# A change to a kernel

A Trainium2 kernel in raw Bass. Each change is traced through the code before it is run; then its result is given, and at the end why.

## The inputs

From the reference program:

~~~python
D_MODEL = 1024
BATCH = 1
SEQ = 256
DEPTH = 2
CTX_LEN = 256
GRID_W = 64
N_MOD = 9
NORM_EPS = 1e-6
D_FF = 2816
ATTN_HEADS = 8
ATTN_KV_HEADS = 2
ATTN_GROUP = ATTN_HEADS // ATTN_KV_HEADS
ATTN_HEAD_DIM = 128
WINDOW = 128
ATTN_BLOCK = 128
ROPE_THETA = 10000.0
GLA_HEADS = 4
GLA_KEY_DIM = 128
GLA_VALUE_DIM = 256
GLA_GATE_RANK = 16
GLA_GATE_TEMP = 16.0
GLA_CHUNK = 64
ATTN_Q_W = ATTN_HEADS * ATTN_HEAD_DIM
ATTN_KV_W = ATTN_KV_HEADS * ATTN_HEAD_DIM
GLA_K_W = GLA_HEADS * GLA_KEY_DIM
GLA_V_W = GLA_HEADS * GLA_VALUE_DIM
CTX_SIDE_COLS = (ATTN_KV_W, ATTN_KV_W, GLA_K_W, GLA_V_W, GLA_GATE_RANK, GLA_GATE_RANK)
QUERY_SIDE_COLS = (ATTN_Q_W, GLA_K_W, GLA_V_W, D_MODEL, D_MODEL)
N_CTX_SIDE = sum(CTX_SIDE_COLS)
IN_COLS = N_CTX_SIDE + sum(QUERY_SIDE_COLS)
kernel_name = 'hybrid_flow_backbone_block'
_drawn_inputs = setup_inputs
def setup_inputs(seed: int = 0) -> dict:
    key = jax.random.key(seed)
    ks = jax.random.split(key, 24)
    f32 = jnp.float32
    def nrm(k, shape, scale):
        return jax.random.normal(k, shape, f32) * scale
    return {
        'x': nrm(ks[0], (BATCH, SEQ, D_MODEL), 1.0),
        'c': nrm(ks[1], (BATCH, D_MODEL), 1.0),
        'ctx': nrm(ks[2], (BATCH, CTX_LEN, D_MODEL), 1.0),
        'c_ctx': nrm(ks[3], (D_MODEL,), 1.0),
        'w_mod': nrm(ks[4], (DEPTH, D_MODEL, N_MOD * D_MODEL), 0.5 * D_MODEL ** -0.5),
        'b_mod': nrm(ks[5], (DEPTH, N_MOD * D_MODEL), 0.02),
        'norm_w': 1.0 + nrm(ks[6], (DEPTH, 3, D_MODEL), 0.02),
        'ffn1_w13': nrm(ks[7], (DEPTH, D_MODEL, 2 * D_FF), D_MODEL ** -0.5),
        'ffn1_w2': nrm(ks[8], (DEPTH, D_FF, D_MODEL), D_FF ** -0.5),
        'ffn2_w13': nrm(ks[9], (DEPTH, D_MODEL, 2 * D_FF), D_MODEL ** -0.5),
        'ffn2_w2': nrm(ks[10], (DEPTH, D_FF, D_MODEL), D_FF ** -0.5),
        'w_in': nrm(ks[11], (DEPTH, D_MODEL, IN_COLS), D_MODEL ** -0.5),
        'q_norm_w': 1.0 + nrm(ks[12], (DEPTH, ATTN_HEAD_DIM), 0.02),
        'k_norm_w': 1.0 + nrm(ks[13], (DEPTH, ATTN_HEAD_DIM), 0.02),
        'attn_sink': nrm(ks[14], (DEPTH, ATTN_HEADS), 0.5),
        'gla_gate_w_fwd': nrm(ks[15], (DEPTH, GLA_GATE_RANK, GLA_K_W), GLA_GATE_RANK ** -0.5),
        'gla_gate_b_fwd': nrm(ks[16], (DEPTH, GLA_K_W), 0.1),
        'gla_gate_w_bwd': nrm(ks[17], (DEPTH, GLA_GATE_RANK, GLA_K_W), GLA_GATE_RANK ** -0.5),
        'gla_gate_b_bwd': nrm(ks[18], (DEPTH, GLA_K_W), 0.1),
        'gla_norm_w': 1.0 + nrm(ks[19], (DEPTH, GLA_VALUE_DIM), 0.02),
        'w_branch_attn': nrm(ks[20], (DEPTH, ATTN_Q_W, D_MODEL), ATTN_Q_W ** -0.5),
        'w_branch_gla': nrm(ks[21], (DEPTH, GLA_V_W, D_MODEL), GLA_V_W ** -0.5),
        'w_out': nrm(ks[22], (DEPTH, D_MODEL, D_MODEL), D_MODEL ** -0.5),
    }
def setup_inputs(seed=0):
    import zlib
    import numpy as np
    out = dict(_drawn_inputs(seed))
    spreads = {}
    factors = {'norm_w': 6.308,
     'q_norm_w': 8.0,
     'k_norm_w': 8.0,
     'attn_sink': 8.0,
     'gla_gate_w_fwd': 2.927,
     'gla_gate_b_fwd': 8.0,
     'gla_gate_w_bwd': 2.771,
     'gla_gate_b_bwd': 8.0,
     'gla_norm_w': 8.0}
    for name, (base, spread) in spreads.items():
        noise = np.random.default_rng([zlib.crc32(name.encode()), seed]).standard_normal(out[name].shape)
        drawn = base * np.exp(spread * noise) if base else spread * noise
        out[name] = jnp.asarray(drawn.astype(out[name].dtype))
    for name, factor in factors.items():
        out[name] = (out[name] * factor).astype(out[name].dtype)
    return out
~~~

## The kernel

This version passes the check below. Parts that the changes do not touch are left out, as marked.

~~~python
from contextlib import ExitStack
import numpy as np
import concourse.bass as bass
import concourse.mybir as mybir
F32 = mybir.dt.float32
F32R = mybir.dt.float32r
U8 = mybir.dt.uint8
ALU = mybir.AluOpType
ACT = mybir.ActivationFunctionType
AX = mybir.AxisListType
P = 128
D = 1024
LN_EXP = "natural_log_exp_and_others"
KT = D // P
S = 256
T2 = 2 * S
# ... lines 17 to 21 left out
FT = D_FF // P
GROUPS = FT // 2
HEADS = 8
KVH = 2
GRP = HEADS // KVH
SCALE = P ** -0.5
GH = 4
DV = 256
RANK = 16
TEMP = 16.0
UW = 256
UN = KT * UW
# ... lines 34 to 40 left out
MODS_IN_FFN = [(2, 6), (8, 4), (12, 5), (17, 1)]
LAST_MOD = MODS - 1
X_ONLY = N_MOD + 5
def schedule():
    start, n = {}, 0
    def take(name, count):
        nonlocal n
        start[name] = n
        n += count
    for l in range(DEPTH):
        for j in range(2):
# ... lines 52 to 59 left out
            take(("ffn_out", k), GROUPS)
# ... lines 61 to 68 left out
def mod_steps(k):
    first, count = MODS_IN_FFN[k]
    every = [(v, kt) for v in range(first, first + count) for kt in range(KT + (v < LAST_MOD))]
    steps, at = {}, 0
    for f, some in enumerate(MOD_STEPS[k]):
        steps[f] = every[at:at + some]
        at += some
# ... lines 76 to 80 left out
def hybrid_backbone(nc, a, out):
    ctx = ExitStack()
    with ctx:
        def sb(name, shape, dt=F32, stack=ctx):
            return stack.enter_context(nc.sbuf_tensor(name, shape, dt))
        def sem(name):
            return ctx.enter_context(nc.semaphore(name))
        PS = ctx.enter_context(nc.psum_tensor("PS", [P, 8, 512], F32))
        xT = sb("xT", [P, KT, T2])
        hH = sb("hH", [P, KT, T2], F32R)
        hL = sb("hL", [P, KT, T2], F32R)
        raw = sb("raw", [P, 2, UN])
        WH = sb("WH", [P, 2, UN], F32R)
        WL = sb("WL", [P, 2, UN], F32R)
# ... lines 95 to 104 left out
        swap = sb("swap", [P, P])
        ropeC = sb("ropeC", [P, S])
        ropeS = sb("ropeS", [P, S])
        amask = sb("amask", [P, 2, P])
# ... lines 109 to 115 stand in the diff
        mrow = sb("mrow", [P, MW // MOD_Q])
        rstd = sb("rstd", [P, T2])
        with ExitStack() as r:
            below_sq = sb("below_sq", [P, FT, T2], stack=r)
# ... lines 120 to 132 left out
        with ExitStack() as r:
            actH = sb("actH", [P, KT, T2], F32R, stack=r)
            actL = sb("actL", [P, KT, T2], F32R, stack=r)
            with ExitStack() as r2:
                kH = sb("kH", [P, KVH, T2], F32R, stack=r2)
                kL = sb("kL", [P, KVH, T2], F32R, stack=r2)
                vH = sb("vH", [P, NTB, UW], F32R, stack=r2)
                vL = sb("vL", [P, NTB, UW], F32R, stack=r2)
                prob = sb("prob", [P, GRP, T2], stack=r2)
                ptH = sb("ptH", [P, NTB, GRP * P], F32R, stack=r2)
                ptL = sb("ptL", [P, NTB, GRP * P], F32R, stack=r2)
                qsq = sb("qsq", [P, 2, T2], stack=r2)
# ... lines 145 to 150 stand in the diff
                    mpart = sb("mpart", [P, 2, T2], stack=r3)
                    below_mH = sb("below_mH", [P, 4, T2], stack=r3)
# ... lines 153 to 159 stand in the diff
                    b2 = sb("b2", [P, 2, T2], stack=r3)
                    dq = sb("dq", [P, 2, 2, T2], stack=r3)
                    A = mrow
                    khn = sb("khn", [P, 2, T2], stack=r3)
                    on = khn
                    st = sb("st", [P, 6, DV], stack=r3)
                    dec = sb("dec", [P, 2, NTB], stack=r3)
        const_in = sem("const_in")
        ones_in = sem("ones_in")
        mfirst_in = [[sem(f"mfirst_in{e}{i}") for i in range(KT)] for e in range(2)]
        x_in = sem("x_in")
        rows_in = sem("rows_in")
# ... lines 172 to 177 stand in the diff
        lo_ready = sem("lo_ready")
        half_done = sem("half_done")
        y_done = sem("y_done")
        out_half = sem("out_half")
# ... lines 182 to 220 left out
        hid_lo = sem("hid_lo")
# ... lines 222 to 258 left out
        lr_ready = sem("lr_ready")
# ... lines 260 to 262 left out
        lg_done = sem("lg_done")
# ... lines 264 to 296 left out
        def half(t, par, e, rows):
            if rows:
                return t[:, par, e * UN // 2:(e + 1) * UN // 2]
            return t[:, par, :].rearrange("p (k e c) -> p e k c", k=KT, e=2)[:, e]
# ... lines 301 to 315 left out
        SLOT = [None, (1, 0), (1, S), (0, 0), (0, S), (1, 0), (1, S), (0, S)]
        SLOT_FREE = [None, 0, 0, 1, 1, 2, 3, 5]
        def level_buf(l, i):
            if l == 0:
                return dq[:, i % 2, :, :]
            b, at = SLOT[i]
            return dq[:, b, :, at:at + S]
# ... lines 323 to 326 left out
        def spare(at):
            return below_sq[:, at:at + 4, S:T2]
        x_tok = [spare(4), spare(8)]
        gate_row, bias_row = spare(12), spare(16)
        def mod_buf(p):
            return mraw[:, 0, p % 2 * D:(p % 2 + 1) * D]
        gate = mraw[:].rearrange("p a b -> p (a b)").rearrange("p (k t) -> p k t", k=KT)
        GATE_STEPS = [[[(3, 0, KT)], [(4, 0, 4)], [(4, 4, KT)], [(5, 0, 3)], [(5, 3, KT)], [(6, 0, KT)], [(7, 0, KT)], []],
# ... lines 335 to 342 stand in the diff
            return mraw[:, 1, c * D:(c + 1) * D]
        ADDED = 6
        FULL = [KT, 0, 6, 0, 0, 0, 0]
        WAIT_C = [None, 4, 6, 4, 4, None]
# ... lines 347 to 366 left out
        PAIR_OF = {START[("ffn_in", k)] + f: (f % 2, GROUPS * k + f // 2 + 1) for k in range(2 * DEPTH) for f in range(FT)}
        block = ctx.enter_context(nc.Block())
        @block.sync
        def _(sp):
            sp.dma_start(rows[0:16, 2, :], a["cond_rows"]).then_inc(rows_in, 16)
            sp.dma_start(ident[:], a["c_ident"]).then_inc(ident_in, 16)
            sp.dma_start(xin[:, 0:2, :], a["x"][0].rearrange("(t p) d -> p t d", p=P)).then_inc(x_in, 16)
            sp.dma_start(xin[:, 2:4, :], a["ctx"][0].rearrange("(t p) d -> p t d", p=P)).then_inc(x_in, 16)
            def load(n, view, shape=KT):
                if n >= 2:
                    sp.wait_ge(lo_ready, 2 * n - 2)
                dst = raw[:, n % 2, :].rearrange("p (k c) -> p k c", k=shape)
                sp.dma_start(dst, view).then_inc(raw_in[n % 2], 16)
            def load_pair(n, f, view):
                if n >= 2:
                    sp.wait_ge(lo_ready, 2 * n - 2)
                dst = raw[:, n % 2, :].rearrange("p (k e c) -> p e k c", k=KT, e=2)
                sp.dma_start(dst[:, 0], view[:, :, f * P:(f + 1) * P]).then_inc(raw_in[n % 2], 16)
                sp.dma_start(dst[:, 1], view[:, :, D_FF + f * P:D_FF + (f + 1) * P]).then_inc(gate_in[f % 2], 16)
            def load_first(kt, part):
                src = a["w_mod"][0][kt * P:(kt + 1) * P, 0:MW].rearrange("p (v e c) -> p e v c", v=2, e=2)[:, part]
                sp.dma_start(first_view(kt, part), src).then_inc(mfirst_in[part][kt], 16)
            def load_mod(p):
                (l, j), kt = divmod(FIRST_MODS + p // KT, N_MOD), p % KT
                if p == KT * (MODS_IN_FFN[1][0] - FIRST_MODS):
                    sp.wait_ge(br_done, 2 * KT)
                if p == KT * (LAST_MOD - FIRST_MODS):
                    sp.wait_ge(br_done, 4 * KT)
                if p < 2:
                    sp.wait_ge(mod_mm, p + 1)
                else:
                    sp.wait_ge(mod_acc, 2 * (p - 1))
                sp.dma_start(mod_buf(p), a["w_mod"][l][kt * P:(kt + 1) * P, j * D:(j + 1) * D]).then_inc(mraw_in[p % 2], 16)
# ... lines 400 to 404 left out
                load_first(kt, 1)
            sp.dma_start(lmask_f[:], a["c_lmask"]).then_inc(lmask_in, 16)
            sp.dma_start(fold[:], a["c_fold"]).then_inc(fold_in, 16)
            sp.dma_start(negsink[:], a["attn_sink"].rearrange("l h -> (l h)").partition_broadcast(P)).then_inc(sink_in, 16)
# ... lines 409 to 419 stand in the diff
                    n = START[("attn_proj", l)]
# ... lines 421 to 430 stand in the diff
                    sp.wait_ge(lo_ready, 2 * n - 2)
                    sp.dma_start(low_rank(raw, n % 2), win_d[l][:, :, COL["lr"]:COL["lr"] + 2 * RANK]).then_inc(raw_in[n % 2], 16)
                    u = n + 1
                    for pr in range(2):
# ... lines 435 to 455 left out
                for f in range(FT + 2):
# ... lines 457 to 461 left out
                    if k == 3 and f == 3:
                        sp.wait_ge(m_ready, DEPTH * KT)
                        sp.dma_start(bias_row, a["b_mod"][DEPTH - 1][(N_MOD - 1) * D:N_MOD * D].rearrange("(q c) -> q c", q=4)
# ... lines 465 to 468 left out
                for g in range(2, GROUPS):
                    load(w2 + g, w2_d[k][:, 2 * g:2 * g + 2, :], 2)
            for b in range(4):
                tok, own = b // 2, slice(b % 2 * 512, (b % 2 + 1) * 512)
                sp.wait_ge(out_ready, b + 1)
                sp.dma_start(out[0][tok * P:(tok + 1) * P, own], xout[:, tok, own]).then_inc(out_in_dram, 16)
            sp.wait_ge(out_in_dram, 16 * 4)
        @block.gpsimd
# ... lines 477 to 483 stand in the diff
                pool.wait_ge(b_ready, q + 1)
                for d, at in ((0, P - 1), (1, 0)):
                    b = b2[:, d, :].rearrange("p (n m) -> p n m", m=P)
                    ins = nc.gpsimd.tensor_tensor(
                        dq[:, 0, d, :].rearrange("p (n m) -> p n m", m=P),
                        b[:, :, at:at + 1].to_broadcast([P, NTB, P]), b, ALU.subtract)
                ins.then_inc(lv_diff, 1)
                for v, m in enumerate(LEVELS):
# ... lines 492 to 500 left out
                    nc.gpsimd.tensor_tensor(ov[:, 0, :, 0, :], fm, bv[:, 0, :, 0, :], ALU.subtract)
                    nc.gpsimd.tensor_tensor(ov[:, 0, :, 1, :], bm, bv[:, 1, :, 1, :], ALU.subtract)
                    nc.gpsimd.tensor_tensor(ov[:, 1, :, 1, :], bv[:, 0, :, 1, :], fm, ALU.subtract)
                    nc.gpsimd.tensor_tensor(ov[:, 1, :, 0, :], bv[:, 1, :, 0, :], bm, ALU.subtract).then_inc(lv_diff, 1)
# ... lines 505 to 508 left out
                    if n > 1 or kt > 1:
                        pool.wait_ge(sq_add_c, adds_c(n) - ADDED + kt)
                    nc.gpsimd.tensor_tensor(sq[:, 0, S:T2], sq[:, 0, S:T2], sq[:, kt, S:T2], ALU.add).then_inc(sq_add_c, 1)
# ... lines 512 to 517 stand in the diff
        @block.scalar
        def _(act):
            act.dma_start(ones[:], a["c_ones"]).then_inc(ones_in, 16)
            act.dma_start(rows[0:72, 0, :], a["b_mod"][0].rearrange("(r p) -> r p", p=P)).then_inc(rows_in, 16)
            act.dma_start(rows[0:72, 1, :], a["b_mod"][1].rearrange("(r p) -> r p", p=P)).then_inc(rows_in, 16)
            act.dma_start(rows[0:48, 3, :], a["norm_w"].rearrange("l j (r p) -> (l j r) p", p=P)).then_inc(rows_in, 16)
            for at, name in ((Q_NORM, "q_norm_w"), (K_NORM, "k_norm_w"), (BIAS_F, "gla_gate_b_fwd"),
                             (BIAS_B, "gla_gate_b_bwd"), (GLA_NORM, "gla_norm_w")):
                src = a[name].rearrange("l (r p) -> (l r) p", p=P)
                act.dma_start(rows[64 + at:64 + at + src.shape[0], 3, :], src).then_inc(rows_in, 16)
            def prep(n, rows=False, only=None):
# ... lines 529 to 533 left out
                for e in range(2) if only is None else (only,):
                    if e and n in PAIR_OF:
                        f, count = PAIR_OF[n]
                        act.wait_ge(gate_in[f], 16 * count)
                    nc.scalar.copy(half(WH, n % 2, e, rows), half(raw, n % 2, e, rows)).then_inc(hi_ready, 1)
# ... lines 539 to 547 left out
            def norm(n):
# ... lines 549 to 568 left out
                def high(kt, c):
                    own = slice(c * S, (c + 1) * S)
                    shift = mod[:, (N_MOD * l + 3 * j) * KT + kt, c:c + 1]
                    if n == 0:
                        act.wait_ge(xn_done, first_at(kt, c))
                        nc.scalar.copy(hH[:, kt, own], sq[:, kt, own]).then_inc(h_hi, 1)
                        return
                    act.wait_ge(xn_done, norm_at(n, kt, c))
                    nc.scalar.activation(hH[:, kt, own], sq[:, kt, own], ACT.Identity, bias=shift).then_inc(h_hi, 1)
# ... lines 578 to 609 left out
            def ffn(k):
                T, g0 = tokens(k), GROUPS * k
                nc.scalar.preload_act_table(ACT.Silu)
                n = START[("ffn_in", k)]
                for i in range(GROUPS):
# ... lines 615 to 618 left out
                    if g:
                        act.wait_ge(hid_lo, g)
                    nc.scalar.activation(sg[:, 0, 0:T], PS[:, 0, 0:T], ACT.Silu).then_inc(silu_done, 1)
                    prep(u + 2, rows=i == GROUPS - 1)
                    if k == 3 and i in (1, 2):
                        act.wait_ge(out_t, i)
                        nc.scalar.copy(x_tok[i - 1], PS[:, 2 + 2 * i:4 + 2 * i, :].rearrange("p a (b c) -> p (a b) c", b=2)).then_inc(xtok_done, 1)
# ... lines 626 to 628 left out
                    nc.scalar.copy(hidH[:, 2 * i:2 * i + 2, 0:T], sg[:, :, 0:T]).then_inc(hid_hi, 1)
                n = START[("ffn_out", k)]
                for g in range(GROUPS):
                    prep(n + g + 1, rows=g < GROUPS - 1)
            def qk_tiles(l, j):
                return [(tile0 * l + 2 * (j - 1) + e, T2 if j == 1 else qtokens(l)) for e in range(2)]
            def attn_proj(l):
                n = START[("attn_proj", l)]
                act.wait_ge(half_done, 2 * (n + 1))
                for b in (0, 2):
                    nc.scalar.copy(vH[:, b:b + 2, :], PS[:, 2 * b:2 * b + 2, 0:UW]).then_inc(v_hi, 1)
# ... lines 640 to 654 left out
                def split(j):
                    for e, (t, T) in enumerate(qk_tiles(l, j)):
                        act.wait_ge(qk_rot, t + 1)
                        dst = kH[:, e, 0:T] if j == 1 else actH[:, 2 * (j - 2) + e, 0:T]
                        nc.scalar.copy(dst, qn[:, e, 0:T]).then_inc(qk_hi, 1)
# ... lines 660 to 675 left out
            def gate_copy(l, t, bank):
# ... lines 677 to 680 left out
                nc.scalar.copy(gate[:, t, 0:T], PS[:, bank, 0:T]).then_inc(ga_raw, 1)
# ... lines 682 to 692 left out
            def attention(l):
                A0, sets = set0[l], SETS[l]
                n = START[("gate_a", l)]
                def parts(i, blocks):
                    for b in blocks:
                        act.wait_ge(at_t, blocks0(l, i) + b + 1)
                        nc.scalar.copy(ptH[:, b, :], PS[:, 4 + b % 2, :]).then_inc(at_pth, 1)
                def result(i):
                    kv, qb = sets[i]
                    act.wait_ge(at_out, A0 + i + 1)
                    nc.scalar.copy(actH[:, GRP * kv:GRP * (kv + 1), qb * P:(qb + 1) * P],
                                   PS[:, 6, :].rearrange("p (g q) -> p g q", g=GRP)).then_inc(at_yh, 1)
                for i, (kv, qb) in enumerate(sets):
# ... lines 706 to 711 left out
                        gate_copy(l, t, 7)
                    if i + 1 < len(sets):
                        exps(l, i + 1)
                    for t in ended[-1:]:
# ... lines 716 to 727 stand in the diff
                nc.scalar.copy(low_rank(WH, n % 2), low_rank(raw, n % 2)).then_inc(hi_ready, 2)
            def sigmoids(l, first, raw_copies):
                T = qtokens(l)
# ... lines 731 to 734 left out
            def branch_g(l):
# ... lines 736 to 738 left out
                for i in range(4):
                    if i < 3:
                        prep(n + i + 2)
                    for kt in (2 * i, 2 * i + 1):
                        act.wait_ge(br_done, 2 * KT * l + KT + kt + 1)
                        nc.scalar.copy(mH[:, kt, 0:T], merged[:, kt, 0:T]).then_inc(m_hi, 1)
            def decay(l, h):
                q = GH * l + h
                act.wait_ge(lg_done, q + 1)
                if q:
                    act.wait_ge(lv_exp, 9 * q)
                for d, at in ((0, BIAS_F), (1, BIAS_B)):
                    act.wait_ge(lg_min, 2 * q + d + 1)
                    nc.scalar.activation(b2[:, d, :], PS[:, 4 + d, :], ACT.Abs, bias=vecT[:, at + GH * l + h:at + GH * l + h + 1]).then_inc(lg_abs, 1)
# ... lines 753 to 756 left out
            def gla_head(l, h, n):
                q, T = GH * l + h, qtokens(l)
                nb, c = T // P, 9 * (GH * l + h)
                pr = h % 2
                def yg_high(g):
                    for e in range(2):
                        act.wait_ge(yg_f, 2 * (GH * l + g) + e + 1)
                        nc.scalar.copy(actH[:, 2 * g + e, 0:T], sgr[:, g % 2, e, 0:T]).then_inc(yg_hi, 1)
# ... lines 765 to 774 left out
                def gate_g(j):
# ... lines 776 to 780 left out
                    nc.scalar.copy(gate[:, t, 0:T], PS[:, 2 + j % 2, 0:T]).then_inc(gg_raw, 1)
# ... lines 782 to 789 left out
                nc.scalar.copy(khn[:], PS[:, 6:8, :]).then_inc(kh_ready, 1)
# ... lines 791 to 793 left out
                nc.scalar.copy(gvn[:], PS[:, 0:2, :].rearrange("p a (b c) -> p (a b) c", c=DV)).then_inc(v_gla, 1)
# ... lines 795 to 824 left out
                if h < GH - 1:
# ... lines 826 to 831 left out
                if h < GH - 1:
# ... lines 833 to 837 left out
            def o_sq_base(l, h):
                return (GH * NTB + 2 * h) if l else NTB * h
            def gla(l):
# ... lines 841 to 843 left out
                for pr in range(2):
                    for z in range(2):
# ... lines 846 to 854 left out
                        if 2 * l + pr:
                            act.wait_ge(lv_prod, 9 * (GH * l + 2 * pr))
                            act.wait_ge(diag_mm, GH * l + 2 * pr)
# ... lines 858 to 882 left out
        def _(dve):
            def prep(n, rows=False, only=None):
                if n >= N_UNITS:
                    return
                for e in range(2) if only is None else (only,):
                    dve.wait_ge(hi_ready, 2 * n + e + 1)
                    nc.vector.tensor_tensor(half(WL, n % 2, e, rows), half(raw, n % 2, e, rows),
                                            half(WH, n % 2, e, rows).bitcast(F32), ALU.subtract).then_inc(lo_ready, 1)
# ... lines 891 to 944 left out
            def first_norm(c, part, also=None):
# ... lines 946 to 951 left out
                def low(kt):
                    dve.wait_ge(h_hi, first_at(kt, c))
                    nc.vector.tensor_tensor(hL[:, kt, own], sq[:, kt, own], hH[:, kt, own].bitcast(F32), ALU.subtract).then_inc(h_ready, 1)
# ... lines 955 to 1006 left out
            def norm(n):
# ... lines 1008 to 1014 left out
                def low(kt, c):
                    own = slice(c * S, (c + 1) * S)
                    dve.wait_ge(h_hi, norm_at(n, kt, c))
                    nc.vector.scalar_tensor_tensor(hL[:, kt, own], sq[:, kt, own], shift[:, kt, c:c + 1],
                                                   hH[:, kt, own].bitcast(F32), ALU.add, ALU.subtract).then_inc(h_ready, 1)
# ... lines 1020 to 1046 left out
            def residual(n, kt, c):
# ... lines 1048 to 1057 left out
                else:
                    k = 2 * (m // 3) + m % 3 // 2
                    at = kt if kt < FULL[n] else kt + c * (KT - FULL[n])
                    if (kt, c) == halves(n)[-1]:
                        dve.wait_ge(half_done, 2 * START[("ffn_out", k)] + 2 * GROUPS)
                    else:
                        dve.wait_ge(y_done, (2 * KT - FULL[1] - 1) * k + at + 1)
# ... lines 1065 to 1067 left out
            def add_squares(n, kt, c=None):
                at = (ADDED - 1) * (n - 1) + kt - 1
                a0, a1 = (0, T2) if c is None else (c * S, (c + 1) * S)
                dve.wait_ge(sq_done, half_at(n, kt, a1 // S - 1))
                if at:
                    dve.wait_ge(sq_add, at)
                nc.vector.tensor_tensor(sq[:, 0, a0:a1], sq[:, 0, a0:a1], sq[:, kt, a0:a1], ALU.add).then_inc(sq_add, 1)
            def ffn(k):
                T, g0 = tokens(k), GROUPS * k
# ... lines 1077 to 1092 left out
                for i in range(GROUPS):
# ... lines 1094 to 1099 left out
                    prep(u + 2, rows=i == GROUPS - 1)
# ... lines 1101 to 1106 left out
                    nc.vector.tensor_tensor(hidL[:, 2 * i:2 * i + 2, 0:T], sg[:, :, 0:T],
                                            hidH[:, 2 * i:2 * i + 2, 0:T].bitcast(F32), ALU.subtract).then_inc(hid_lo, 1)
                n, m = START[("ffn_out", k)], ffn_norm(k) + 1
                for g in range(GROUPS - 1):
# ... lines 1111 to 1115 left out
                for kt in range(KT):
                    residual(m, kt, 0)
                    if kt < 2:
                        prep(n + GROUPS, only=kt)
# ... lines 1120 to 1125 left out
            def attn_proj(l):
                n = START[("attn_proj", l)]
                for b in (0, 2):
                    dve.wait_ge(v_hi, 2 * l + b // 2 + 1)
                    nc.vector.tensor_tensor(vL[:, b:b + 2, :], PS[:, 2 * b:2 * b + 2, 0:UW], vH[:, b:b + 2, :].bitcast(F32),
                                            ALU.subtract).then_inc(v_ready, 1)
# ... lines 1132 to 1147 left out
                def low(j):
                    for e, (t, T) in enumerate(qk_tiles(l, j)):
# ... lines 1150 to 1152 left out
                        nc.vector.tensor_tensor(lo, qn[:, e, 0:T], hi.bitcast(F32), ALU.subtract).then_inc(qk_ready, 1)
# ... lines 1154 to 1169 left out
            def maxima(l, i):
                A0, (kv, qb) = set0[l], SETS[l][i]
                k0, nkb = keys(qb)
                for e in range(2):
# ... lines 1174 to 1181 left out
                    at = HEADS * l + GRP * kv + 2 * e
                    ns = negsink[:, at:at + 2]
                    nc.vector.scalar_tensor_tensor(small[:, 8 + 2 * e:10 + 2 * e], small[:, two], -SCALE, ns, ALU.mult, ALU.min).then_inc(at_negmax, 1)
                    dve.wait_ge(at_negmax, done + 1)
                    nc.vector.tensor_tensor(small[:, 12 + 2 * e:14 + 2 * e], small[:, 8 + 2 * e:10 + 2 * e], ns, ALU.subtract).then_inc(at_nm, 1)
# ... lines 1187 to 1201 left out
            def attention(l):
                A0, sets = set0[l], SETS[l]
                n = START[("gate_a", l)]
                def parts(i, blocks):
                    for b in blocks:
                        dve.wait_ge(at_pth, blocks0(l, i) + b + 1)
                        nc.vector.tensor_tensor(ptL[:, b, :], PS[:, 4 + b % 2, :], ptH[:, b, :].bitcast(F32), ALU.subtract).then_inc(at_ptl, 1)
                def result(i):
# ... lines 1210 to 1212 left out
                    nc.vector.tensor_tensor(actL[:, heads, cols], PS[:, 6, :].rearrange("p (g q) -> p g q", g=GRP),
                                            actH[:, heads, cols].bitcast(F32), ALU.subtract).then_inc(at_yl, 1)
                for i, (kv, qb) in enumerate(sets):
# ... lines 1216 to 1219 left out
                    if i + 1 < len(sets):
                        maxima(l, i + 1)
                    parts(i, range(2, nkb))
                    if i + 1 < len(sets):
# ... lines 1224 to 1236 stand in the diff
                n = START[("branch_g", l)]
                def low(kt):
                    dve.wait_ge(m_hi, KT * l + kt + 1)
                    nc.vector.tensor_tensor(mL[:, kt, 0:T], merged[:, kt, 0:T], mH[:, kt, 0:T].bitcast(F32), ALU.subtract).then_inc(m_ready, 1)
# ... lines 1241 to 1253 left out
            def decay_min(l, h):
                q = GH * l + h
                dve.wait_ge(lg_done, q + 1)
                for d, at in ((0, BIAS_F), (1, BIAS_B)):
                    nc.vector.tensor_scalar(dq[:, 0, d, :], PS[:, 4 + d, :], vecT[:, at + GH * l + h:at + GH * l + h + 1], 0.0,
                                            ALU.add, ALU.min).then_inc(lg_min, 1)
            def decay_sums(l, h):
                q = GH * l + h
                dve.wait_ge(lg_ln, q + 1)
                nc.vector.tensor_tensor(dq[:, 0, :, :], dq[:, 0, :, :], b2[:], ALU.subtract).then_inc(g_ready, 1)
# ... lines 1264 to 1270 left out
            def gla_head(l, h, n):
                q, T = GH * l + h, qtokens(l)
                nb, c = T // P, 9 * (GH * l + h)
# ... lines 1274 to 1353 left out
                def yg_low(g):
                    for e in range(2):
                        dve.wait_ge(yg_hi, 2 * (GH * l + g) + e + 1)
                        ins = nc.vector.tensor_tensor(actL[:, 2 * g + e, 0:T], sgr[:, g % 2, e, 0:T], actH[:, 2 * g + e, 0:T].bitcast(F32), ALU.subtract)
# ... lines 1358 to 1360 left out
                if h < GH - 1:
# ... lines 1362 to 1367 left out
                if h < GH - 1:
# ... lines 1369 to 1439 left out
        def _(pe):
            mm = nc.tensor.matmul
            def mm3(o, wh, wl, ah, al, start, stop, rest=False):
                mm(o, wh, ah, start=start, stop=False, skip_group_check=rest)
                mm(o, wh, al, start=False, stop=False, skip_group_check=rest)
                return mm(o, wl, ah, start=False, stop=stop, skip_group_check=rest)
            def weights(par):
                return (WH[:, par, :].rearrange("p (k c) -> p k c", k=KT), WL[:, par, :].rearrange("p (k c) -> p k c", k=KT))
            def unit_cols(n, bank, rh, rl, T, tiles=2, step=1, between=None):
                wh, wl = weights(n % 2)
# ... lines 1450 to 1459 left out
            def tile_cols(n, m, bank, rh, rl, T, k0=0, k1=KT):
                wh, wl = weights(n % 2)
# ... lines 1462 to 1468 left out
            def cols_step(n, kt, c, end, bank, step=1):
                wh, wl = weights(n % 2)
# ... lines 1471 to 1476 left out
            def rows_step(n, kt, c, end):
                wh, wl = weights(n % 2)
# ... lines 1479 to 1486 left out
            def first_two(norm, step, bank, way):
                n, cs = next_units(norm)[0], norm_tokens(norm) // S
                wh, wl = weights((n + 1) % 2)
# ... lines 1490 to 1504 left out
            def first_units():
                for part in range(2):
                    for c in range(2):
                        for u, bank in ((0, 2), (1, 3)):
                            wh, wl = weights(u)
# ... lines 1510 to 1526 left out
            def unit_rows(n, bank, between=None):
                pe.wait_ge(lo_ready, 2 * n + 2)
                wh, wl = weights(n % 2)
# ... lines 1530 to 1559 left out
            def mod_total(v):
# ... lines 1561 to 1564 left out
                mm(PS[:, 5, 0:n], fold[:], mrow[:, 0:n], start=True, stop=True).then_inc(mod_sum, 1)
# ... lines 1566 to 1610 left out
            def ffn(k):
# ... lines 1612 to 1626 left out
                def down(g, e, m, a0=0, a1=T):
                    f = 2 * g + e
                    wh = WH[:, (n + g) % 2, :].rearrange("p (k c) -> p k c", k=2)
                    wl = WL[:, (n + g) % 2, :].rearrange("p (k c) -> p k c", k=2)
                    return mm3(PS[:, m, a0:a1], wh[:, e, m * P:(m + 1) * P], wl[:, e, m * P:(m + 1) * P],
                               hidH[:, f, a0:a1], hidL[:, f, a0:a1], f == 0, f == FT - 1, a0 > 0)
                def down_rows(g, e, b):
                    f, tok, own = 2 * g + e, slice(b // 2 * P, (b // 2 + 1) * P), slice(b % 2 * 512, (b % 2 + 1) * 512)
                    wh = WH[:, (n + g) % 2, :].rearrange("p (k c) -> p k c", k=2)[:, e, own]
                    wl = WL[:, (n + g) % 2, :].rearrange("p (k c) -> p k c", k=2)[:, e, own]
                    mm(PS[:, 4 + b, :], hidH[:, f, tok], wh, start=f == 0, stop=False)
                    mm(PS[:, 4 + b, :], hidH[:, f, tok], wl, start=False, stop=False)
                    return mm(PS[:, 4 + b, :], hidL[:, f, tok], wh, start=False, stop=f == FT - 1)
                if k == 3:
                    pe.wait_ge(mod_done, MODS)
                    for g in range(GROUPS - 1):
                        pe.wait_ge(hid_lo, g0 + g + 1)
# ... lines 1644 to 1648 left out
                    g = GROUPS - 1
                    pe.wait_ge(hid_lo, g0 + g + 1)
# ... lines 1651 to 1656 left out
                pe.wait_ge(hid_lo, g0 + 1)
# ... lines 1658 to 1665 left out
                pe.wait_ge(gated_a, g0 + GROUPS)
# ... lines 1667 to 1669 left out
                pe.wait_ge(gated_b, g0 + GROUPS)
# ... lines 1671 to 1674 left out
                for g in range(1, GROUPS - 1):
                    pe.wait_ge(hid_lo, g0 + g + 1)
# ... lines 1677 to 1681 left out
                g, norm = GROUPS - 1, ffn_norm(k) + 1
                pe.wait_ge(hid_lo, g0 + g + 1)
# ... lines 1684 to 1702 left out
            def scores(l, i):
# ... lines 1704 to 1712 left out
                for g in range(GRP):
                    q = slice(qb * P, (qb + 1) * P)
                    ins = mm3(PS[:, g, 0:nkb * P], actH[:, GRP * kv + g, q], actL[:, GRP * kv + g, q],
# ... lines 1716 to 1718 left out
            def attn_proj(l):
# ... lines 1720 to 1723 left out
                def qk_sums(j):
                    for e, (t, T) in enumerate(qk_tiles(l, j)):
# ... lines 1726 to 1728 left out
                        mm(PS[:, 6 + e, 0:T], ones[:], qsq[:, e, 0:T], start=True, stop=True).then_inc(qk_ss, 1)
                def swaps(j):
                    for e, (t, T) in enumerate(qk_tiles(l, j)):
                        pe.wait_ge(qk_n, t + 1)
                        mm(PS[:, 2 * (j % 3) + e, 0:S], swap[:], qn[:, e, 0:S], start=True, stop=True).then_inc(qk_swap, 1)
                for j in range(2, 6):
# ... lines 1735 to 1738 left out
                    unit_cols(n + j, 2 * (j % 3), hH, hL, qtokens(l))
# ... lines 1740 to 1752 left out
            def gate_cols(l, t, bank, k0=0, k1=KT):
                tile_cols(START[("gate_a", l)] + t // 2, t % 2, bank, hH, hL, qtokens(l), k0, k1)
            def attention(l):
# ... lines 1756 to 1763 left out
                def values(i, blocks):
                    kv, qb = sets[i]
                    k0, nkb = keys(qb)
                    for b in blocks:
# ... lines 1768 to 1770 left out
                        ins = mm3(PS[:, 6, :], vH[:, kb, v], vL[:, kb, v], ptH[:, b, :], ptL[:, b, :], b == 0, b == nkb - 1)
# ... lines 1772 to 1778 left out
                for i, (kv, qb) in enumerate(sets):
# ... lines 1780 to 1799 left out
                    if not last:
                        gates(GATE_STEPS[l][i][-1:])
                    elif nkb > 2:
                        rank_cols(l, KT // 2, KT)
# ... lines 1804 to 1814 stand in the diff
                T = qtokens(l)
                n = START[("branch_g", l)]
                pe.wait_ge(st_step, 6 * GH * (l + 1))
                pe.wait_ge(yg_ready, GH * (l + 1) - 1)
                for t in range(3):
                    if t == 2:
                        pe.wait_ge(r_ready, GH * (l + 1))
                    tile_cols(n + t // 2, t % 2, t, actH, actL, T, 0, KT - 2)
                pe.wait_ge(yg_ready, GH * (l + 1))
                for t in range(3):
                    tile_cols(n + t // 2, t % 2, t, actH, actL, T, KT - 2, KT)
# ... lines 1826 to 1832 stand in the diff
            def turn(l, h):
                nb = qtokens(l) // P
                pe.wait_ge(on_ready, GH * l + h + 1)
                for e in range(2):
# ... lines 1837 to 1840 left out
            def gla_head(l, h, n):
                q, T = GH * l + h, qtokens(l)
                nb, c = T // P, 9 * (GH * l + h)
                pr = h % 2
                def diagonal():
# ... lines 1846 to 1849 left out
                    for b in range(nb):
                        blk = slice(b * P, (b + 1) * P)
                        ins = mm(PS[:, 5, blk], gkq[:, pr, 0, blk], gkq[:, pr, 1, blk], start=True, stop=True)
# ... lines 1853 to 1861 left out
                def level(i):
# ... lines 1863 to 1867 left out
                    for b in range(nb):
                        blk = slice(b * P, (b + 1) * P)
                        ins = mm(PS[:, 4, blk], level_buf(l, i)[:, 0, blk], level_buf(l, i)[:, 1, blk], start=True, stop=True)
                    ins.then_inc(lv_mm, 1)
                def updates():
# ... lines 1873 to 1875 left out
                    for d, blocks in ((0, (2, 3, 0)), (1, (3, 2, 1))):
                        for s, b in enumerate(blocks):
                            o = PS[:, d, s * DV:(s + 1) * DV] if s < 2 else PS[:, 5, d * DV:(d + 1) * DV]
                            ins = mm(o, khn[:, d, b * P:(b + 1) * P], gvn[:, b, :], start=True, stop=True)
# ... lines 1880 to 1884 left out
                if l == 0:
                    unit_rows(n, 0, [diagonal, hats, lv[1], lv[2]])
                    at = {5: lv[3], 10: lv[4], 13: updates, 16: lv[5], 22: lv[6], 28: lv[7]}
                else:
                    unit_rows(n, 0, [nothing, diagonal, hats, lv[1]])
                    at = {3: lv[2], 7: lv[3], 11: lv[4], 14: updates, 16: lv[5], 21: lv[6], 26: lv[7]}
# ... lines 1891 to 1900 left out
                rh, rl = (actH, actL) if h < 2 else (hH, hL)
                for k in range(4 * KT):
# ... lines 1903 to 1906 left out
                    if k + 1 in at:
                        at[k + 1]()
# ... lines 1909 to 1911 left out
                for b in range(nb):
# ... lines 1913 to 1920 left out
                    for z, (lhs, rhs) in enumerate(parts):
                        ins = mm(o, lhs, rhs, start=z == 0, stop=z == len(parts) - 1)
                ins.then_inc(o_done, 1)
                if h < GH - 1:
                    logits(l, h + 1)
                for e in range(2):
                    evicted(2 + e)
                    tile_cols(n + 3, e, 2 + e, hH, hL, T)
                turn(l, h)
            def gla(l):
                n = START[("gla_proj", l)]
                u = n + 1
                for pr in range(2):
                    for z in range(2):
                        if pr:
# ... lines 1936 to 1941 stand in the diff
                    for h in (2 * pr, 2 * pr + 1):
                        gla_head(l, h, u)
                        u += 4
            def out_proj(l):
# ... lines 1946 to 1965 left out
                wh, wl = weights(u % 2)
                for c in range(2):
                    own = slice(c * S, (c + 1) * S)
                    for m in range(2):
# ... lines 1970 to 1972 left out
                        for kt in range(KT):
                            ins = mm3(PS[:, 6 + m, own], wh[:, kt, m * P:(m + 1) * P], wl[:, kt, m * P:(m + 1) * P],
# ... lines 1975 to 1989 left out
_INPUTS = ["x", "ctx", "w_mod", "b_mod", "norm_w", "ffn1_w13", "ffn1_w2", "ffn2_w13", "ffn2_w2", "w_in", "q_norm_w",
           "k_norm_w", "attn_sink", "gla_gate_w_fwd", "gla_gate_b_fwd", "gla_gate_w_bwd", "gla_gate_b_bwd", "gla_norm_w",
# ... lines 1992 to 2021 left out
~~~

## The check

Each version is built for the chip and then run in the instruction-level simulator with its race detector on. The run must end, and the outputs must be finite and agree with the reference within bounds. A version can fail by a data race, a semaphore race, a deadlock, NaN or inf, wrong values, a read of memory that it has not written, or a refusal by the build. The simulator fills memory that was never written with NaN and refuses most reads of bytes that still belong to an earlier tile.

## Change 1, to the kernel above

~~~diff
--- before.py
+++ after.py
@@ -109,7 +109,7 @@
         lmask = sb("lmask", [P, len(LEVELS), P], U8)
         negsink = sb("negsink", [P, DEPTH * HEADS])
         epsc = sb("epsc", [P, 2])
-        gw = sb("gw", [32, 2, GH * P])
+        gw = sb("gw", [P, 2, GH * P], F32R)
         coefA = sb("coefA", [P, KT, 2])
         coefG = sb("coefG", [P, KT, 2])
         small = sb("small", [P, 44])
@@ -145,6 +145,7 @@
                 qrs = sb("qrs", [P, 2, T2], stack=r2)
                 qn = sb("qn", [P, 2, T2], stack=r2)
                 qt = sb("qt", [P, 2, 2, S], stack=r2)
+                gw_raw = sb("gw_raw", [2 * RANK, 2, GH * P], stack=r2)
             with ExitStack() as r2:
                 merged = sb("merged", [P, KT, T2], stack=r2)
                 with ExitStack() as r3:
@@ -153,7 +154,7 @@
                     mH = sb("mH", [P, KT, T2], F32R, stack=r3)
                     mL = sb("mL", [P, KT, T2], F32R, stack=r3)
                 with ExitStack() as r3:
-                    lrT = sb("lrT", [32, T2], stack=r3)
+                    lrT = sb("lrT", [P, T2], F32R, stack=r3)
                     gkq = sb("gkq", [P, 2, 2, T2], stack=r3)
                     gvn = sb("gvn", [P, NTB, DV], stack=r3)
                     sgr = sb("sgr", [P, 2, 2, T2], stack=r3)
@@ -172,6 +173,10 @@
         sink_in = sem("sink_in")
         gw_in = sem("gw_in")
         gw_zero = sem("gw_zero")
+        gw_hi = sem("gw_hi")
+        gw_lo = sem("gw_lo")
+        lr_hi = sem("lr_hi")
+        lr_lo = sem("lr_lo")
         out_in_dram = sem("out_in_dram")
         raw_in = [sem("raw_in0"), sem("raw_in1")]
         hi_ready = sem("hi_ready")
@@ -335,8 +340,8 @@
                       [[(3, 0, KT), (4, 0, KT)]] + [[(t, 0, KT)] for t in (5, 6, 7)]]
         LR_SET = [5, 2]
         LR_BANK = 2
-        def low_rank(t, par):
-            return t[:, par, :].rearrange("p (k c) -> p k c", k=KT)[:, :, 0:2 * RANK]
+        def low_rank(t, par, at=0, count=1):
+            return t[:, par, :].rearrange("p (k c) -> p k c", k=KT)[:, :, 2 * RANK * at:2 * RANK * (at + count)]
         def conditions(v):
             return range(1 if v >= X_ONLY else 2)
         def mod_sums(c):
@@ -409,11 +414,9 @@
             for dst, name in ((swap, "c_swap"), (ropeC, "c_cos"), (ropeS, "c_sin"), (amask, "c_amask")):
                 sp.dma_start(dst[:], a[name]).then_inc(const_in, 16)
             def load_gates(l):
-                sp.wait_ge(gw_zero, 1)
-                if l:
-                    sp.wait_ge(lg_done, GH * l)
-                sp.dma_start(gw[0:RANK, 0, :], a["gla_gate_w_fwd"][l]).then_inc(gw_in, 16)
-                sp.dma_start(gw[RANK:2 * RANK, 1, :], a["gla_gate_w_bwd"][l]).then_inc(gw_in, 16)
+                sp.wait_ge(gw_zero, l + 1)
+                sp.dma_start(gw_raw[0:RANK, 0, :], a["gla_gate_w_fwd"][l]).then_inc(gw_in, 16)
+                sp.dma_start(gw_raw[RANK:2 * RANK, 1, :], a["gla_gate_w_bwd"][l]).then_inc(gw_in, 16)
             for k in range(2 * DEPTH):
                 l = k // 2
                 if k % 2 == 1:
@@ -421,10 +424,11 @@
                     cols = [COL["av"], COL["ak"]] + [COL["aq"] + j * UW for j in range(4)]
                     for j, c in enumerate(cols):
                         load(n + j, win_d[l][:, :, c:c + UW])
+                        if j == 3:
+                            load_gates(l)
                     n = START[("gate_a", l)]
                     for i in range(4):
                         load(n + i, win_d[l][:, :, COL["ga"] + i * UW:COL["ga"] + (i + 1) * UW])
-                    load_gates(l)
                     n = START[("gla_proj", l)]
                     def load_in(n, c):
                         load(n, win_d[l][:, :, c:c + UW])
@@ -477,7 +481,6 @@
         def _(pool):
             nc.gpsimd.memset(epsc[:, 0:1], EPS)
             nc.gpsimd.memset(epsc[:, 1:2], 1.0).then_inc(eps_ready, 1)
-            nc.gpsimd.memset(gw[:], 0.0).then_inc(gw_zero, 1)
             nc.gpsimd.memset(cst[:], 0.0).then_inc(cst_zero, 1)
             def diffs(l, q):
                 T = qtokens(l)
@@ -512,6 +515,8 @@
             for l in range(DEPTH):
                 if l:
                     add_squares(3 * l)
+                pool.wait_ge(hid_lo, GROUPS * (2 * l + 1))
+                nc.gpsimd.memset(gw_raw[:], 0.0).then_inc(gw_zero, 1)
                 add_squares(3 * l + 1)
                 for h in range(GH):
                     diffs(l, GH * l + h)
@@ -716,12 +721,21 @@
                         gate_copy(l, t, 7)
                     if i == 0:
                         prep(n + 3)
+                    if i < 3:
+                        gate_weights(l, i)
                     if i == LR_SET[l]:
                         prep_rank(n + 4)
                 prep(n + 5)
                 result(len(sets) - 1)
                 act.wait_ge(half_done, 2 * (n + 5))
-                nc.scalar.copy(lrT[:], PS[0:2 * RANK, LR_BANK, :]).then_inc(lr_ready, 1)
+                nc.scalar.copy(lrT[0:2 * RANK, :], PS[0:2 * RANK, LR_BANK, :])
+                nc.scalar.copy(lrT[6 * RANK:8 * RANK, :], PS[0:2 * RANK, LR_BANK, :]).then_inc(lr_hi, 1)
+                nc.scalar.copy(lrT[2 * RANK:4 * RANK, :], PS[2 * RANK:4 * RANK, LR_BANK, :]).then_inc(lr_ready, 1)
+            def gate_weights(l, i):
+                act.wait_ge(gw_in, 32 * (l + 1))
+                if l:
+                    act.wait_ge(lg_done, GH * l)
+                nc.scalar.copy(gw[2 * RANK * i:2 * RANK * (i + 1), :, :], gw_raw[:]).then_inc(gw_hi, 1)
             def prep_rank(n):
                 act.wait_ge(raw_in[n % 2], (n // 2 + 1) * 16)
                 act.wait_ge(half_done, 2 * n - 2)
@@ -1224,13 +1238,20 @@
                         scale(l, i + 1)
                     if i == 0:
                         prep(n + 3)
+                    if i == 1:
+                        dve.wait_ge(gw_hi, 3 * l + 1)
+                        nc.vector.tensor_tensor(gw[6 * RANK:8 * RANK, :, :], gw_raw[:], gw[0:2 * RANK, :, :].bitcast(F32),
+                                                ALU.subtract).then_inc(gw_lo, 1)
                     if i == LR_SET[l]:
                         prep_rank(n + 4)
                 prep(n + 5)
                 result(len(sets) - 1)
+                dve.wait_ge(lr_hi, l + 1)
+                nc.vector.tensor_tensor(lrT[4 * RANK:6 * RANK, :], PS[0:2 * RANK, LR_BANK, :], lrT[0:2 * RANK, :].bitcast(F32),
+                                        ALU.subtract).then_inc(lr_lo, 1)
             def prep_rank(n):
                 dve.wait_ge(hi_ready, 2 * n + 2)
-                nc.vector.tensor_tensor(low_rank(WL, n % 2), low_rank(raw, n % 2), low_rank(WH, n % 2).bitcast(F32),
+                nc.vector.tensor_tensor(low_rank(WH, n % 2, 1), low_rank(raw, n % 2), low_rank(WH, n % 2).bitcast(F32),
                                         ALU.subtract).then_inc(lo_ready, 2)
             def branch_g(l):
                 T = qtokens(l)
@@ -1804,11 +1825,12 @@
                     values(i, range(nkb // 2, nkb))
             def rank_cols(l, k0, k1):
                 n = START[("gla_proj", l)]
-                wh, wl = low_rank(WH, n % 2), low_rank(WL, n % 2)
+                both, wh = low_rank(WH, n % 2, 0, 2), low_rank(WH, n % 2)
                 if k0 == 0:
                     pe.wait_ge(lo_ready, 2 * n + 2)
                 for kt in range(k0, k1):
-                    ins = mm3(PS[0:2 * RANK, LR_BANK, :], wh[:, kt, :], wl[:, kt, :], hH[:, kt, :], hL[:, kt, :], kt == 0, kt == KT - 1)
+                    mm(PS[0:4 * RANK, LR_BANK, :], both[:, kt, :], hH[:, kt, :], start=kt == 0, stop=kt == KT - 1)
+                    ins = mm(PS[0:2 * RANK, LR_BANK, :], wh[:, kt, :], hL[:, kt, :], start=False, stop=kt == KT - 1, skip_group_check=True)
                 if k1 == KT:
                     ins.then_inc(half_done, 2)
             def branch_g(l):
@@ -1826,7 +1848,9 @@
                 for t in range(3, KT):
                     tile_cols(n + t // 2, t % 2, t, actH, actL, T)
             def logits(l, h):
-                pe.wait_ge(gw_in, 32 * (l + 1))
+                if h == 0:
+                    pe.wait_ge(gw_hi, 3 * (l + 1))
+                    pe.wait_ge(gw_lo, l + 1)
                 for d in range(2):
                     ins = mm(PS[:, 4 + d, :], gw[:, d, h * P:(h + 1) * P], lrT[:], start=True, stop=True)
                 ins.then_inc(lg_done, 1)
@@ -1936,6 +1960,7 @@
                             pe.wait_ge(st_step if z == 0 else r_ready, (6 if z == 0 else 1) * (GH * l + 2))
                         elif z:
                             pe.wait_ge(lr_ready, l + 1)
+                            pe.wait_ge(lr_lo, l + 1)
                             logits(l, 0)
                         unit_cols(u, 2 * z, hH, hL, T2 if z == 0 else qtokens(l))
                         u += 1
~~~

### Trace

1. The hunks in diff order.
 - `gw` goes from 32 to 128 partitions and to F32R; bytes per partition unchanged.
 - `gw_raw` is a new 32-partition tile at the end of the attention stack.
 - `lrT` goes to 128 partitions, F32R.
 - Four semaphores are added: `gw_hi`, `gw_lo`, `lr_hi`, `lr_lo`.
 - `low_rank` gains a column offset and count.
 - `load_gates` targets `gw_raw`, waits `gw_zero` at l+1, and moves to after load j == 3 of the projection.
 - Pool: the `gw` memset goes; each layer gets a `hid_lo` wait and a `gw_raw` memset.
 - ACT: `gate_weights` after sets 0 to 2; three `lrT` copies.
 - DVE: gate low part at set 1, `lrT` low part at the end, low-rank residue now in `WH` columns 32:64.
 - PE: `rank_cols` writes 64 partitions of bank 2; new waits in `logits` and `gla`.

2. Arithmetic. `both` is [wh | wl], so PS[0:32] = wh·hH + wh·hL and PS[32:64] = wl·hH. `lrT` then holds hi(A), B, lo(A), hi(A) in four 32-row bands. `gw` holds hi three times and lo in rows 96:128. The K=128 product is hi·(hiA + B + loA) + lo·hiA; only lo·loA and lo·B are lost, the size the existing three-product split already drops. The zero halves come from the memset, since forward fills rows 0:16 of plane 0 and backward rows 16:32 of plane 1.

3. PSUM accumulation in bank 2. At kt = 0 the 64-row matmul has `start=True`; it clears and sets quadrants 0 and 1. The 32-row matmul has `start=False` and adds into quadrant 0. At kt = 4 both add; at kt = 7 the wide one has stop and the narrow one follows with `skip_group_check=True`. The Trainium skill's PSUM page says stop has no effect on hardware and bits are per quadrant and column, so quadrant 0 keeps accumulating and quadrant 1 gets eight additions. `half_done` sits on the last matmul, and matmuls complete in program order.

4. Are `WH` columns 32:64 free when DVE writes them? ACT waits `half_done` at 2n-2, so unit n-2 has been read, then increments `hi_ready` by 2; DVE waits `hi_ready` at 2n+2; PE waits `lo_ready` at 2n+2. The next ACT write to that half waits for `half_done` of this unit. The chain orders all three accesses.

5. Space and aliasing of `gw_raw`, taking `NTB` = 4. Offsets in its stack: kH 0, kL 4096, vH 8192, vL 12288, prob 16384, ptH 24576, ptL 32768, qsq 40960, qrs 45056, qn 49152, qt 53248, `gw_raw` 57344 to 61440. The sibling stack: merged 16384, then lrT 2048, gkq 8192, gvn 4096, sgr 8192, b2 4096, dq 8192, khn 4096, st 6144, dec 32, ending at 61472. The maximum does not grow. The new tile overlaps `st` and the tail of `mL` (45056 to 61440).

6. With actH and actL below, `gw_raw` starts at 90112 in the outer region. Two FT × T2 hidden buffers would take exactly 90112, which would put `sg` there; those declarations are left out. The pool wait fits it: `hid_lo` at GROUPS·(2l+1) is 11 for l = 0 and 33 for l = 1, the end of the hidden stage of ffn 0 and ffn 2. The last `hid_lo` increment is on the DVE read of `sg`, after the `gated` writes and the ACT copy to `hidH`. That reader is finished. Other tenants at those offsets are in left-out lines.

7. `gw_raw` against later tenants in the same layer. ACT reads it after sets 0, 1, 2; DVE after set 1. Layer 1 has four sets by `GATE_STEPS`, so all three trips occur. `st` and `mL` are used in the GLA phase and later. `result` on ACT comes after all copies, DVE's `result` follows the `at_yh` chain, and PE's first logits wait for `gw_hi` 3(l+1) and `gw_lo`. No GLA writer runs ahead of these readers on the printed lines.

8. Layer 1 reuse. Could the second memset hit layer 0's readers? It waits `hid_lo` 33, long after them on DVE and ACT. The two l = 1 DMAs follow `gw_zero` 2, so they cannot fill layer 0's wait of `gw_in` 32. ACT rewrites `gw` after `lg_done` 4, all four layer-0 heads; DVE writes rows 96:128 after `gw_hi` 4, which descends from it.

9. Can the queues block each other? SP at j == 3 stops on `gw_zero`, which depends on pool and `hid_lo`; ffn loads were already issued. Pool reaches the l = 1 wait after `add_squares(3)`, whose norm precedes ffn 2, and `add_squares(4)` needs residuals that follow the hidden stage. ACT posts the first `gw_hi` at the end of set 0, while DVE asks for it at the end of set 1. No cycle appears.

10. Final copies. ACT waits `half_done` 2(n+5), unit n+4, the rank unit. `lr_hi` is on the second copy; does it cover the first, which writes rows 0:32? The skill describes ACT as strict FIFO, although the deep-pipeline warning concerns a following reader. Here the reader is on another engine, behind a later, equally long copy on the same queue, with the increment at that copy's completion. The in-order stream covers it.

11. The third ACT copy reads bank 2 at partitions 32:64 while DVE may read partitions 0:32. A PSUM collision? The skill's PSUM page limits the collision to one bank × quadrant; these are quadrants 1 and 0, and the measured different-quadrant pairs ran clean. Both are reads.

12. The next PE write to bank 2 is `unit_cols(u, 2 * z, …)` with z = 1. Before it stand `lr_ready` (third copy) and `lr_lo` (DVE), so both readers are finished. Banks 0 and 1 for z = 0 are not touched by these copies.

13. `lrT` rows 32:128 now overlie `prob` there. ACT writes after the last `result`, hence after the value matmuls that consumed the transposed probabilities. All 128 rows and 512 columns are written before logits.

14. Operands. Both logits operands are F32R, written as F32R by ACT and DVE. Band starts 0, 32, 64, 96 span 32 partitions each. The two DVE SBUF inputs, `gw_raw` and `gw[0:32]`, both start in quadrant 0. The DVE low part of `lrT` has one PSUM input. Pool touches only SBUF.

15. Removed waits: the `gw_in` wait in `logits` is replaced by `gw_hi` and `gw_lo`; later heads inherit them by PE order. The `lg_done` wait moved from SP to ACT, the new writer of `gw`.

16. No fault was found. The riskiest new access is the `gw_raw` memset over the hidden-stage bytes, closed by `pool.wait_ge(hid_lo, GROUPS * (2 * l + 1))`; next is the two-engine read of bank 2, separated by quadrant. What remains open is the left-out list of aliased tiles. The forecast is a pass.

Verdict before the run: it passes the check (chance of passing: 83 in 100).

### Result

The version passed the check. It also gave the right result on a Trainium2 chip.

## Why change 1 passed

A near version failed with a data race:

~~~text
PsumBankConflict: PSUM bank conflict (core 0): DVE READ(PS) and the earlier Activation READ(PS) both use PSUM bank 2, partitions 0-31, and nothing orders them: the earlier instruction is Activation instruction #332 and engine DVE is only synchronized with Activation instructions through #330.
Prior Instruction I-1898 : ACT TensorCopy out=[dt.float32r@lrT_set+49152:[[512, 32], [1, 512]]] in=[dt.float32@PS_set+1024:[[4096, 32], [1, 512]]]  update:S[lr_ready]++1
[cut]
~~~

From that version to this one:

~~~diff
--- before.py
+++ after.py
@@ -729,7 +729,7 @@
                 result(len(sets) - 1)
                 act.wait_ge(half_done, 2 * (n + 5))
-                nc.scalar.copy(lrT[0:2 * RANK, :], PS[0:2 * RANK, LR_BANK, :]).then_inc(lr_hi, 1)
+                nc.scalar.copy(lrT[0:2 * RANK, :], PS[0:2 * RANK, LR_BANK, :])
+                nc.scalar.copy(lrT[6 * RANK:8 * RANK, :], PS[0:2 * RANK, LR_BANK, :]).then_inc(lr_hi, 1)
                 nc.scalar.copy(lrT[2 * RANK:4 * RANK, :], PS[2 * RANK:4 * RANK, LR_BANK, :]).then_inc(lr_ready, 1)
-                nc.scalar.copy(lrT[6 * RANK:8 * RANK, :], PS[0:2 * RANK, LR_BANK, :]).then_inc(lr_ready, 1)
             def gate_weights(l, i):
                 act.wait_ge(gw_in, 32 * (l + 1))
@@ -1960,5 +1960,5 @@
                             pe.wait_ge(st_step if z == 0 else r_ready, (6 if z == 0 else 1) * (GH * l + 2))
                         elif z:
-                            pe.wait_ge(lr_ready, 2 * (l + 1))
+                            pe.wait_ge(lr_ready, l + 1)
                             pe.wait_ge(lr_lo, l + 1)
                             logits(l, 0)
~~~

The tightest place is the end of `attention(l)`, where ACT and DVE both read PSUM bank 2. ACT copies partitions 0-31 twice, into `lrT[0:2 * RANK, :]` and `lrT[6 * RANK:8 * RANK, :]`; DVE subtracts from the same partitions into `lrT[4 * RANK:6 * RANK, :]`.

In this version `lr_hi` is incremented by the second of those copies, so `dve.wait_ge(lr_hi, l + 1)` places DVE behind both. The copy still unordered with DVE, the one carrying `lr_ready`, reads `PS[2 * RANK:4 * RANK, LR_BANK, :]`, partitions 32-63, another quadrant.

The near version put `lr_hi` on the first copy and issued the second read of partitions 0-31 last. The message names that pair: ACT I-1898, updating `lr_ready`, against a DVE read of bank 2, partitions 0-31, with DVE synchronized only through Activation #330 while the reader is #332.

The rule is in the message and in the PSUM page: two engines may not access one bank and 32-partition quadrant at once, two reads included; different quadrants ran clean.

PE overwrites bank 2 with the second unit only after `lr_ready` and `lr_lo`.

The trace in hindsight. The forecast was right. Steps 10 and 11 decided it: `lr_hi` stands on the second copy of partitions 0-31, and the third copy reads another quadrant. Step 12 then covers the next PE write.

Step 2 is too strong in "only lo·loA and lo·B are lost": B is also stored in F32R with no low band of its own, so hi·lo(B), a term of the same small size, is dropped too. That does not change the forecast.

Step 6 rested on left-out declarations for the hidden buffers, and step 9 on left-out parts of the queues. The pass answers those doubts for the simulator, and the reported chip run gave the right result.

To carry over. When a change adds a second engine's read of a PSUM bank, list every read of that bank and quadrant on both engines, and check that the semaphore waited on covers the last of them, not only the first.
